# A change to a kernel

A Trainium2 kernel in raw Bass. Each change is traced through the code before it is run; then its result is given, and at the end why.

## The inputs

From the reference program:

~~~python
D_MODEL = 2048
BATCH = 1
SEQ = 256
DEPTH = 1
HEAD_DIM = 128
N_Q_HEADS = 8
N_KV_HEADS = 2
GQA_GROUP = N_Q_HEADS // N_KV_HEADS
ATTN_WIDTH = N_Q_HEADS * HEAD_DIM
KV_WIDTH = N_KV_HEADS * HEAD_DIM
WINDOW = 128
BLOCK = 128
SPAN = BLOCK + 2 * WINDOW
N_BUCKETS = 32
MAX_DISTANCE = 128
POOL_SIZES = (2, 4, 8, 16)
N_POOL_GROUPS = len(POOL_SIZES)
POOL_WIDTH = D_MODEL // 2
POOL_GROUP_WIDTH = POOL_WIDTH // N_POOL_GROUPS
SPLIT_WIDTHS = (ATTN_WIDTH, KV_WIDTH, KV_WIDTH, ATTN_WIDTH, POOL_WIDTH, POOL_WIDTH)
SPLIT_POINTS = tuple(int(s) for s in np.cumsum(SPLIT_WIDTHS)[:-1])
IN_WIDTH = int(sum(SPLIT_WIDTHS))
N_BRANCHES = 2
EPS = 1e-6
NEG_INF = -1e30
HEAD_DIM_A = 64
HQ_A = 16
HKV_A = 4
GQA_GROUP_2 = HQ_A // HKV_A
ROPE_THETA = 10000.0
H_B = 4
DK_B = D_MODEL // 2 // H_B
DV_B = D_MODEL // H_B
GK_RANK = 16
GK_NORMALIZER = 16.0
CHUNK = 64
D_FF = ((8 * D_MODEL // 3 + 255) // 256) * 256
CONV_WIDTH = 3
Q_A = HQ_A * HEAD_DIM_A
KV_A = HKV_A * HEAD_DIM_A
def setup_inputs(seed=0):
    out = dict(first_inputs(seed))
    for name, value in second_inputs(seed + 1).items():
        if name != "x":
            out[name + "_2"] = value
    return out
def setup_inputs(seed=0):
    import zlib
    import numpy as np
    out = dict(_drawn_inputs(seed))
    spreads = {}
    factors = {'rel_bias_table': 8.0,
     'pre_norm_g': 8.0,
     'post_norm_g': 8.0,
     'attn_sink': 8.0,
     'pool_scale': 8.0,
     'w_branch_attn': 4.642,
     'b_merge': 8.0,
     'mix_norm_pre_2': 5.105,
     'mix_norm_post_2': 8.0,
     'attn_sinks_2': 64.0,
     'b_gk_2': 4.331,
     'gla_norm_2': 8.0,
     'ffn_norm_pre_2': 21.434,
     'ffn_norm_post_2': 34.958,
     'conv_b_2': 21.545}
    for name, (base, spread) in spreads.items():
        noise = np.random.default_rng([zlib.crc32(name.encode()), seed]).standard_normal(out[name].shape)
        drawn = base * np.exp(spread * noise) if base else spread * noise
        out[name] = jnp.asarray(drawn.astype(out[name].dtype))
    for name, factor in factors.items():
        out[name] = (out[name] * factor).astype(out[name].dtype)
    return out
~~~

## The kernel

This version passes the check below. Parts that the changes do not touch are left out, as marked.

~~~python
from contextlib import ExitStack
import numpy as np
import concourse.bass as bass
from concourse import mybir
F32 = mybir.dt.float32
F32R = mybir.dt.float32r
I32 = mybir.dt.int32
ALU = mybir.AluOpType
ACT = mybir.ActivationFunctionType
AX = mybir.AxisListType
P = 128
T = 256
D = 2048
# ... lines 14 to 19 stand in the diff
HEADS1, KV1 = 8, 2
HEADS2, KV2, HD2 = 16, 4, 64
GH, DK, DV, CH = 4, 256, 512, 64
NC = T // CH
FF = 5632
FT = FF // P
POOLS = (2, 4, 8, 16)
PADW = 8
LINE = 512
def t5_bucket(rel):
    half, exact = 16, 8
# ... lines 31 to 67 left out
class Group:
    def __init__(self, w, col, step, slabs, operand, evac, tiles=QUAD, chunks=QUAD, bank0=0, **kw):
        self.w, self.col, self.step, self.slabs, self.operand, self.evac = w, col, step, slabs, operand, evac
        self.tiles, self.chunks, self.bank0, self.kw = tiles, chunks, bank0, kw
        self.cols = tiles * P
        self.size = chunks * self.cols
class Segment:
    def __init__(self, name, bodies, groups, hooks=None, late=None, mod=None, pre=(), post=()):
        self.name, self.bodies, self.groups, self.hooks, self.late = name, bodies, groups, hooks or {}, late or {}
        self.mod, self.pre, self.post = mod, pre, post
        self.slabs = sum(g.slabs for g in groups)
        self.tiles = sum(g.tiles for g in groups)
        self.list = [(g, s) for g in groups for s in range(g.slabs)]
def build(nc, A, out):
    ctx = ExitStack()
    with ctx:
        base = nc.sbuf_base + (-nc.sbuf_base) % 64
        KB = 1024
# ... lines 86 to 93 left out
        WST = at("w_stage", [P, 4, SLAB], F32, take(32 * KB))
# ... lines 95 to 100 left out
        PROJ = at("proj", [P, 60, T], F32, o_proj)
# ... lines 102 to 104 left out
        MST = at("mod_stage", [P, 2, D // 2], F32, o_mod)
# ... lines 106 to 117 left out
        COL = at("columns", [P, 680], F32, take(2720))
        MODV = at("mod_cols", [P, 9 * KT], F32, take(576))
        AFF = at("affine_cols", [P, 3 * KT], F32, take(192))
# ... lines 121 to 134 left out
        X = [psum(f"extra{m}") for m in range(4)]
        names = {}
        def sem(name):
            if name not in names:
                names[name] = ctx.enter_context(nc.semaphore(name))
            return names[name]
        resid = nc.dram_tensor("resid", [KT, P, T], F32, kind="Internal").ap()
# ... lines 142 to 149 left out
        col, packs, at_row, at_col = {}, [[]], 0, 0
# ... lines 151 to 160 left out
        NP = len(packs)
        pack_rows = [sum(n for _, _, n in p) for p in packs]
        ROWS = proj_tile("vector_rows", [P, NP, P], F32, 40)
        XTOK = proj_tile("x_tokens", [P, 2, D], F32, 0)
        XT0 = 16
        OHOT = proj_tile("onehot", [33, LINE], F32, 48)
        TABX = proj_tile("table_ext", [33, HEADS1], F32, 50)
        TABB = proj_tile("table_wide", [33, P], F32, 51)
        LINEB = proj_tile("line_rows", [P, 2, LINE], F32, 52)
        def vec_src(name):
            if name.startswith("conv_w") and name != "conv_w_2":
                return A["conv_w_2"][0, int(name[-1]), :].rearrange("(t p) -> t p", p=P)
            a = A[name]
            return a[0].rearrange("(t p) -> t p", p=P)
        w_in, w_merge = A["w_in"][0], A["w_merge"][0]
        w_in2 = A["w_in_2"][0]
        gp = lambda c, w=w_in, s=512, tile=None: Group(w, c, s, 4, "main", "proj", tile=c // P if tile is None else tile)
        attn_hooks = lambda o, a: {o + s: [(f"attn{s + 1}", a)] for s in range(4)}
        attn_late = lambda o, a: {o + 3: [("attn5", a)]}
        segs = []
# ... lines 181 to 185 left out
        segs[-1].groups[0].kw["tile_step"] = 12
        segs.append(Segment("gate_p1", 1, [gp(4096)], mod=(2, 2, 14), post=[("mod_end", 2), ("silu1", 0), ("v1", 0)]))
        for kv in range(2):
            arg = dict(blk=1, kv=kv, first=4 * kv)
            segs.append(Segment(f"merge{kv}", 4, [Group(w_merge, 2048 * kv, 512, 4, "main", "gate", bias=col["b_merge"] + 16 * kv,
                                                        slot=16 * kv)],
                                hooks=attn_hooks(0, arg), late=attn_late(0, arg), mod=(3, 2, 8 * kv), post=[("mod_end", 3)] if kv else []))
        segs.append(Segment("branch1", 4, [
            Group(A["w_branch_attn"][0], 0, 512, 2, "attn", "merge_a", n0=0),
            Group(A["w_branch_pool"][0], 0, 512, 2, "main", "merge_b", n0=0)], mod=(4, 2, 0), pre=[("poolmix", 0), ("prep_y", 1)]))
        segs.append(Segment("out1", 4, [Group(A["w_out"][0], 0, 512, 4, "main", "proj", tile=16)], mod=(4, 2, 8),
                            pre=[("prep_merged", 0)], post=[("mod_end", 4), ("resid", 0)]))
# ... lines 198 to 221 stand in the diff
                behind.update({0: [("conv", (1, -1, first))], 1: [("hid", (1, -1, first))]})
            segs.append(Segment(name, n, [Group(A["w_up_2"][0], 512 * first, 512, 4, "main", "ffn"),
                                          Group(A["w_up_2"][0], FF + 512 * first, 512, 4, "main", "ffn")], hooks=behind,
                                pre=[] if first else [("prep_h", 2)], post=[("last_hid", 0)] if first else []))
        for name, n, first in (("down", 3, 0), ("down_last", 1, 3)):
            segs.append(Segment(name, n, [Group(A["w_down_2"][0], P * (4 * first + j), 512, 4, "hid", "late", tiles=1,
                                                chunks=11, bank0=j, tile=4 * first + j) for j in range(4)],
                                post=[("resid", 2)] if first else []))
        s0 = t0 = m0 = g0 = n0 = b0 = 0
        for sg in segs:
# ... lines 232 to 239 left out
            n0 += sum(g.evac == "merge_b" for g in sg.groups) * sg.bodies
            assert sg.slabs % 4 == 0
        SLABS = s0
        MOD0_ROWS = 32
        mod_w = [(A["w_ada"][0], p) for p in range(3)] + [(A["w_mod_2"][0], p) for p in range(6)]
# ... lines 245 to 258 stand in the diff
            rows = sg.mod[1] if sg.mod else 0
            return {s: [r for r in range(rows) if r * sg.slabs // rows == s] for s in range(sg.slabs)} if rows else {}
        def repeat(eng, n, body):
            if n == 1:
                body(0)
            else:
                with eng.Fori(0, n) as i:
                    body(i)
        def positive(eng, s, value):
            if isinstance(value, int):
                if value > 0:
                    eng.wait_ge(s, value)
            else:
                eng.wait_ge(s, value)
        w_landed = [sem(f"slab_landed{s}") for s in range(4)]
        m_landed = [sem(f"mod_landed{s}") for s in range(2)]
        hi_made, lo_made, slab_used = sem("hi_made"), sem("lo_made"), sem("slab_used")
        bank_done, low_ready, evac_done = sem("bank_done"), sem("low_ready"), sem("evac_done")
        mod0_rows, mod_rows = sem("mod0_rows"), sem("mod_rows")
        macc_zero, mod_summed, modv_ready = sem("macc_zero"), sem("mod_summed"), sem("modv_ready")
        op_ready = sem("operand_ready")
        op_count = {}
        total = 0
        for name in ("prep_h0", "prep_y1", "prep_merged0", "prep_h1", "prep_y2", "prep_merged1", "prep_h2"):
            total += {"prep_y1": 2}.get(name, 4)
            op_count[name] = total
        seg_op = {"u0": ("prep_h0", 4), "branch1": ("prep_y1", 2), "out1": ("prep_merged0", 4), "gk": ("prep_h1", 4),
# ... lines 286 to 292 stand in the diff
        rden, probs_ready, pt_ready, pt_copied = sem("rden"), sem("probs_ready"), sem("pt_ready"), sem("pt_copied")
        av_ready, y_evac, y_hi, y_done = sem("av_ready"), sem("y_evac"), sem("y_hi"), sem("y_done")
        VTOK = proj_tile("v_tokens", [P, 2, T], F32, 10)
        KD = proj_tile("k_both_halves", [P, KV2, T], F32, 52)
        KB_ = proj_tile("k_head", [P, T], F32, 56)
        VS = proj_tile("v_head", [P, 2, HD2], F32, 57)
# ... lines 299 to 302 left out
        bias_cols = sem("bias_cols")
# ... lines 304 to 310 left out
        PU = proj_tile("pool_in", [P, 2, UPW], F32, 48)
# ... lines 312 to 335 left out
        ST = proj_tile("gla_state", [P, 2, DV], F32, 52)
# ... lines 337 to 343 stand in the diff
        xt_bank, xt_copied = sem("xt_bank"), sem("xt_copied")
        vec_t, vec_copied, c_ready = sem("vec_transposed"), sem("vec_copied"), sem("c_ready")
        line_col, line_mm, line_copied = sem("line_col"), sem("line_mm"), sem("line_copied")
        sq_ready, sq_used, sum_ready, x3_read, rs_ready = sem("sq_ready"), sem("sq_used"), sem("sum_ready"), sem("x3_read"), sem("rs_ready")
        scaled, affine, op_hi = sem("scaled"), sem("affine"), sem("operand_hi")
        r_scaled, new_x = sem("resid_scaled"), sem("new_x")
        pool_ready, pool_mixed, pool_out = sem("pool_ready"), sem("pool_mixed"), sem("pool_out")
        sg_made, sg_used, v_t, v_copied = sem("sigmoid_made"), sem("silu_made"), sem("v_transposed"), sem("v_copied")
        z_ready, z_copied, lnz, gcum = sem("z_ready"), sem("z_copied"), sem("lnz"), sem("gcum")
        sin_arg, sin_made, swapped, roped, k_dup = sem("sin_arg"), sem("sin_made"), sem("swapped"), sem("roped"), sem("k_dup")
        conv_in, conv_mid, conv_out = sem("conv_in"), sem("conv_mid"), sem("conv_out")
        conv_sig, ffn_gated, hid_val, hid_hi, hid_done = sem("conv_sig"), sem("ffn_gated"), sem("hid_val"), sem("hid_hi"), sem("hid_done")
        out_t, out_copied = sem("out_transposed"), sem("out_copied")
        gs = {k: sem("gla_" + k) for k in ("og_in", "vf", "vt", "vb", "diff", "exps", "qe", "ke", "dec", "qin", "diff2", "exp2", "ks",
                                           "kt", "ktok", "at", "atm", "o", "su", "st", "oev", "sq", "sum", "rt", "rs",
                                           "sig", "gate", "n1", "n2", "y")}
        after_norm = {0: "prep_h0", 1: None}
        def tiles_done(sg, i, m=0):
            return sg.tile0 + m + 1 + i * sg.tiles
        def tile_of(g, i, m):
            return g.kw["tile"] + m + i * g.kw.get("tile_step", QUAD)
# ... lines 365 to 377 left out
        def _(sp):
            def mod0(p, i, j):
                w, part = mod_w[p]
                n = 16 * p + 4 * i + j if isinstance(i, int) else i * 4 + (16 * p + j)
                if not isinstance(n, int) or n >= 4:
                    sp.wait_ge(mod0_rows, n - 3)
                src = w.rearrange("(c q) n -> c q n", q=P)[bass.ds(i * 4 + j, 1), :, part * D:(part + 1) * D]
                sp.dma_start(WST[:, j, :], src.squeeze(0)).then_inc(w_landed[j], 16)
            for j in range(4):
                mod0(0, 0, j)
            with sp.Fori(1, 4) as i:
                for j in range(4):
                    mod0(0, i, j)
# ... lines 391 to 420 stand in the diff
            nc.gpsimd.memset(SM[:, :], EPS).then_inc(const_set, 1)
            nc.gpsimd.memset(TABX[:, :], NEG).then_inc(line_set, 1)
            nc.gpsimd.memset(ROWS[:, :, :], 0.0).then_inc(vec_set, 1)
            nc.gpsimd.memset(MACC[:, :], 0.0).then_inc(macc_zero, 1)
            pool.dma_start(IDENT[:, :], A["k_ident"]).then_inc(start["const_in"], 16)
            pool.dma_start(SINK[:, 0:HEADS1], A["attn_sink"][0].partition_broadcast(P)).then_inc(start["const_in"], 16)
            pool.dma_start(SINK[:, HEADS1:], A["attn_sinks_2"][0].partition_broadcast(P)).then_inc(start["const_in"], 16)
            pool.dma_start(OHOT[:, :], A["k_onehot"]).then_inc(start["line_in"], 16)
            pool.wait_ge(line_set, 1)
            pool.dma_start(TABX[0:32, :], A["rel_bias_table"]).then_inc(start["line_in"], 16)
            pool.wait_ge(xt_copied, 8)
# ... lines 432 to 446 left out
            def stage(what, k):
                if what == "mod_end" and k < 8:
                    zero_acc(k)
                if what == "gla_gate":
                    pool.wait_ge(merge_tiles, 16)
                    pool.wait_ge(new_x, 4)
                    pool.dma_start(WGK[:, :], A["w_gk_up_2"][0]).then_inc(start["gk_in"], 16)
                    pool.dma_start(SCANM[:, :], A["k_scanmask"][0].partition_broadcast(P)).then_inc(start["gk_in"], 16)
                if what == "rope":
                    pool.wait_ge(gcum, 8)
                    pool.dma_start(PERM[:, :], A["k_perm"]).then_inc(start["rope_in"], 16)
                    pool.dma_start(INVF[:, :], A["k_invfreq"]).then_inc(start["rope_in"], 16)
                    pool.dma_start(POSI[:, :], A["positions_2"][0].partition_broadcast(P)).then_inc(start["rope_in"], 16)
                    pool.dma_start(BIAS[:, :, :].rearrange("q b n -> q (b n)"), A["k_mask2"]).then_inc(start["mask_in"], 16)
                if what == "resid":
                    if k < 2:
                        for j in range(4):
                            pool.wait_ge(new_x, 4 * k + j + 1)
                            pool.dma_start(resid[4 * j:4 * j + 4].rearrange("t q n -> q t n"),
                                           PROJ[:, 32 + 4 * j:36 + 4 * j, :]).then_inc(start["resid_stored"], 16)
# ... lines 467 to 482 left out
            for sg in segs:
# ... lines 484 to 488 left out
                    def body(i, sg=sg):
                        arg = sg.hooks[0][0][1]
                        u = unit(arg, i)
                        pool.wait_ge(start["lines_stored"], 16 * HEADS1)
                        pool.wait_ge(biased, u)
                        for b in range(2):
                            first = 255 - P * b
                            line = lines[bass.ds(u, 1), first:first + P * (LINE - 1)].squeeze(0)
                            pool.dma_start(BIAS[:, b, :], line.rearrange("(q k) -> q k", k=LINE - 1)[:, 0:T])\
                                .then_inc(bias_landed, 16)
                        store_gate(sg, sg.groups[0], i, 0)
# ... lines 500 to 508 left out
                    def body(i, sg=sg):
                        if sg.name == "gates2":
                            pool.wait_ge(gs["y"], i * 4)
                            pool.dma_start(OG[:, :, :], gates[1, bass.ds(i * 4 + 32, 4)].rearrange("t q n -> q t n"))\
                                .then_inc(gs["og_in"], 16)
                        for e, g in enumerate(sg.groups):
                            pool.wait_ge(evac_done, sg.tile0 + 4 * (e + 1) + i * sg.tiles)
                            slot = g.kw["slot"] + i * g.kw.get("slot_step", 4)
                            pool.dma_start(gates[1, bass.ds(slot, 4)].rearrange("t q n -> q t n"), GST[1][:, :, :])\
                                .then_inc(gate_stored, 16)
# ... lines 519 to 523 left out
                if sg.name in ("branch1", "branch2"):
# ... lines 525 to 529 left out
                    def body(i):
                        for n0_ in range(per):
                            n = i * per + n0_
                            pool.wait_ge(merge_tiles, (n + 4 * blk) * 4)
                            for half in range(2):
                                pool.dma_start(GL[:, half, :, :],
                                               gates[blk, bass.ds(n * 4 + 16 * half, 4)].rearrange("t q n -> q t n"))\
                                    .then_inc(gates_in, 16)
# ... lines 538 to 543 left out
        def _(act):
# ... lines 545 to 548 left out
                act.wait_ge(chain["act"], links[0])
            def activate(o, i_, f, **kw):
# ... lines 551 to 569 stand in the diff
                    return
                s1 = s + 1
                act.wait_ge(w_landed[s1 % 4], landed(sg, i, s1))
                g1 = sg.slab0 + s1 + i * sg.slabs
                positive(act, slab_used, g1 - 1)
                activate(WH[:, s1 % 2, 0:size], WST[:, s1 % 4, 0:size], ACT.Copy).then_inc(hi_made, 1)
            def evac_low(sg, i, g, e, m, t):
                if m == g.tiles - 1:
                    act.wait_ge(slab_used, sg.slab0 + sum(x.slabs for x in sg.groups[:e + 1]) + i * sg.slabs)
                else:
                    act.wait_ge(bank_done, sg.bank_base + sum(x.tiles - 1 for x in sg.groups[:e]) + m + 1 + i * sg.banks)
# ... lines 581 to 587 left out
            def norm(k, ready, src, src0):
# ... lines 589 to 598 left out
            def stage(what, k, sg):
# ... lines 600 to 651 left out
                if what == "v1" or what == "rope":
                    blk = 1 if what == "v1" else 2
# ... lines 654 to 669 left out
            def hook(name, arg, i):
                if name == "attn1":
                    u = unit(arg, i)
                    positive(act, scores_ready, u)
                    take_wait(30)
                    if arg["blk"] == 1:
                        q = PROJ[:, bass.ds(i + arg["first"], 1), :].squeeze(1)
# ... lines 677 to 687 stand in the diff
                    act.wait_ge(conv_out, b * 8 + 4)
                    activate(SG[:, :, :], CV[:, :, :], ACT.Sigmoid).then_inc(conv_sig, 1)
                if name == "hid":
# ... lines 691 to 693 left out
                    activate(HID[:, bass.ds(b * 4, 4), 0:T], CV[:, :, :], ACT.Copy).then_inc(hid_hi, 1)
                if name == "attn2":
# ... lines 696 to 698 left out
                    for a in range(nh):
                        for b in range(2):
# ... lines 701 to 707 stand in the diff
                if name == "attn4":
                    u = unit(arg, i)
                    act.wait_ge(pt_ready, u + 1)
                    positive(act, av_ready, u)
                    for a in range(n_heads(arg)):
                        ins = activate(PTS[:, a, :, :], X[2 + a][:, :].rearrange("q (b n) -> q b n", b=2), ACT.Copy)
                    ins.then_inc(pt_copied, 1)
# ... lines 715 to 740 left out
                if name == "gla7":
# ... lines 742 to 744 left out
                    activate(VF[:, :, :], PROJ[:, bass.ds(h * 4 + 28, 4), :], ACT.Square).then_inc(gs["sq"], 1)
                if name == "gla8":
                    h = i
                    act.wait_ge(gs["sum"], h + 1)
                    activate(RSH[:, :], X[0][:, 0:T], ACT.Sqrt, bias=EPSC, scale=1.0 / DV).then_inc(gs["rt"], 1)
                if name == "gla8":
                    h = i
# ... lines 752 to 758 stand in the diff
            for n, sg in enumerate(segs):
                for what, k in sg.pre:
                    stage(what, k, sg)
                def body(i):
                    s = 0
                    t = sg.tile0 + i * sg.tiles
                    for e, g in enumerate(sg.groups):
                        for q in range(g.slabs):
                            split_hi(sg, i, n, s)
                            for h in sg.hooks.get(s, ()):
                                hook(*h, i)
                            s += 1
                        if g.evac == "merge_a":
                            mg = sg.merge0 + g.kw["n0"] + i * (len(sg.groups) // 2)
                            act.wait_ge(gates_in, mg * 32 + 32)
                            activate(GL[:, :, :, :], GL[:, :, :, :], ACT.Sigmoid).then_inc(sig_ready, 1)
                        if "bias" in g.kw:
                            activate(BM[:, :], COL[:, bass.ds(i * 4 + g.kw["bias"], 4)], ACT.Copy).then_inc(bias_cols, 1)
                            act.wait_ge(bias_cols, i + (g.kw["slot"] // 4 + 1))
                        for m in range(g.tiles):
                            evac_low(sg, i, g, e, m, t + m)
                        t = t + g.tiles
                        for h in sg.late.get(s - 1, ()):
                            hook(*h, i)
# ... lines 783 to 786 left out
        def _(dve):
            links = [0]
            def link(ins):
                links[0] += 1
# ... lines 791 to 816 stand in the diff
                stt(MACC[:, :], WST[:, j, :], CSI[:, bass.ds(i * 4 + j, 1)], MACC[:, :], ALU.mult, ALU.add)\
                    .then_inc(mod0_rows, 1)
            def stage_mod_end(part):
                dve.wait_ge(mod_summed, part + 1)
                tt(MODV[:, part * KT:(part + 1) * KT], X[3][:, 0:KT], COL[:, mod_b[part]:mod_b[part] + KT], ALU.add)\
                    .then_inc(modv_ready, 1)
            dve.wait_ge(macc_zero, 1)
            dve.wait_ge(c_ready, 2)
# ... lines 825 to 831 left out
            def mod_row(sg, i, r):
                part, rows, first = sg.mod
                dve.wait_ge(macc_zero, part + 1)
                c = part_csi(part) + first + r
                for half in range(2):
                    n2 = sg.mod0 + 2 * r + half + i * (2 * rows)
# ... lines 838 to 989 left out
            def hook(name, arg, i):
# ... lines 991 to 1019 left out
                if name == "attn2":
# ... lines 1021 to 1025 left out
                    else:
                        dve.wait_ge(start["mask_in"], 16)
# ... lines 1028 to 1030 left out
                    dve.wait_ge(biased, u + 1)
                    nc.vector.tensor_reduce(MX[:, 0:2 * nh], SC[:, 0:nh, :, :].rearrange("q a b n -> q (a b) n"), AX.X,
# ... lines 1033 to 1039 stand in the diff
                if name == "attn3":
                    u = unit(arg, i)
# ... lines 1042 to 1052 left out
                if name == "attn5":
                    u = unit(arg, i)
                    dve.wait_ge(av_ready, u + 1)
                    if arg["blk"] == 1:
                        dve.wait_ge(sg_used, 1)
                        tt(YT[:, :], X[0][:, 0:T], PROJ[:, bass.ds(i + (12 + arg["first"]), 1), :].squeeze(1), ALU.mult)\
                            .then_inc(y_evac, 1)
# ... lines 1060 to 1066 stand in the diff
                v4 = lambda ap: ap.rearrange("q d (c n) -> q d c n", c=NC)
                if name == "gla0":
                    h = i
                    b = v4(PROJ[:, bass.ds(h * 2 + GB, 2), :])
                    positive(dve, gs["st"], h * 3)
# ... lines 1072 to 1171 left out
            for n, sg in enumerate(segs):
# ... lines 1173 to 1178 left out
                if sg.name == "up_first":
                    dve.wait_ge(start["resid_stored"], 128)
                    dve.wait_ge(op_ready, op_count["prep_h2"])
# ... lines 1182 to 1188 stand in the diff
                    t = sg.tile0 + i * sg.tiles
# ... lines 1190 to 1199 stand in the diff
                        t = t + g.tiles
                        for h in sg.late.get(s - 1, ()):
                            hook(*h, i)
                repeat(dve, sg.bodies, body)
                for what, k in sg.post:
                    stage(what, k, sg)
        @block.tensor
        def _(pe):
# ... lines 1208 to 1215 stand in the diff
            pe.wait_ge(start["x_in"], 16)
            pe.wait_ge(vec_copied, NP)
            for b in range(8):
                if b >= 4:
                    pe.wait_ge(xt_copied, b - 3)
# ... lines 1221 to 1223 left out
                ins.then_inc(xt_bank, 1)
            pe.wait_ge(xt_copied, 8)
            for h in range(HEADS1):
                pe.wait_ge(line_col, h + 1)
                if h >= 2:
                    pe.wait_ge(line_copied, h - 1)
                mm(X[h % 2][:, :], TABB[:, :], OHOT[:, :], start=True, stop=True).then_inc(line_mm, 1)
            pe.wait_ge(line_copied, HEADS1)
            def mod_end(part):
                if part < 2:
                    pe.wait_ge(mod0_rows, 16 * (part + 1))
# ... lines 1235 to 1242 stand in the diff
                for t in range(KT):
                    ins = mm(X[3][:, t:t + 1], MACC[:, t * P:(t + 1) * P], ONES[:, 0:1], start=True, stop=True)
                ins.then_inc(mod_summed, 1)
            def norm(k):
                positive(pe, x3_read, k)
# ... lines 1248 to 1254 left out
                ins.then_inc(sum_ready, 1)
            def stage(what, k, sg):
# ... lines 1257 to 1263 stand in the diff
                    for b in range(8):
                        half, c = b // 4, b % 4
# ... lines 1266 to 1281 left out
                if what in ("v1", "rope"):
                    blk = 1 if what == "v1" else 2
# ... lines 1284 to 1310 left out
            def hook(name, arg, i):
                if name == "attn1":
# ... lines 1313 to 1315 left out
                    for a in range(n_heads(arg)):
                        for b in range(2):
                            if arg["blk"] == 1:
                                q, k = QB[:, b * P:(b + 1) * P], PROJ[:, 8 + arg["kv"], :]
                            else:
                                q, k = QB[64 * a:64 * a + 64, b * P:(b + 1) * P], KB_[64 * a:64 * a + 64, :]
                            ins = mm(X[a][:, b * T:(b + 1) * T], q, k, start=True, stop=True)
                    ins.then_inc(scores_ready, 1)
                if name == "attn3":
                    u = unit(arg, i)
# ... lines 1326 to 1331 stand in the diff
                                ins = nc.tensor.transpose(X[2 + a][:, kb * T + b * P:kb * T + (b + 1) * P],
                                                          SC[:, a, b, kb * P:(kb + 1) * P], IDENT[:, :])
                    ins.then_inc(pt_ready, 1)
                if name == "attn4":
                    u = unit(arg, i)
                    pe.wait_ge(pt_copied, u + 1)
                    pe.wait_ge(v_copied, arg["blk"])
# ... lines 1339 to 1396 left out
                if name == "gla7":
                    h = i
                    pe.wait_ge(gs["sq"], h + 1)
# ... lines 1400 to 1408 stand in the diff
                if sg.name == "gates2":
                    pe.wait_ge(y_evac, 16)
                    pe.wait_ge(pt_copied, 16)
                    pe.wait_ge(modv_ready, 7)
                def body(i):
# ... lines 1414 to 1466 left out
    arrays, A = {}, {}
    for name, a in given.items():
        arrays[f"in_{name}"] = a
        A[name] = nc.dram_tensor(f"in_{name}", a.shape, mybir.dt.from_np(a.dtype), kind="ExternalInput").ap()
# ... lines 1471 to 1474 left out
~~~

## The check

Each version is built for the chip and then run in the instruction-level simulator with its race detector on. The run must end, and the outputs must be finite and agree with the reference within bounds. A version can fail by a data race, a semaphore race, a deadlock, NaN or inf, wrong values, a read of memory that it has not written, or a refusal by the build. The simulator fills memory that was never written with NaN and refuses most reads of bytes that still belong to an earlier tile. The race detector takes semaphore waits and drains, with what follows from them, as order. Queue order serves between TensorE's matmuls and transposes, except in the row-tile case below; on another engine it does not order a compute instruction's write after an earlier compute instruction's read, whatever the distance. It also counts as data races, when nothing orders them, two engines on one PSUM bank and 32-partition quadrant, reads included; two matmuls from different row tiles of one tiling mode into one bank and quadrant; and two Pool instructions in which different Q7 cores both read or both write the same 16 partitions, the cores being counted from each operand's start partition. A wait on an engine's compute instruction covers its earlier compute instructions. Most reads of SBUF or PSUM bytes last written under another tensor's name are refused, padding included.

## Change 1, to the kernel above

~~~diff
--- before.py
+++ after.py
@@ -14,6 +14,7 @@
 KT = D // P
 QUAD = 4
 SLAB = 2048
+LEAD = 3
 EPS = 1e-6
 NEG = -1e30
 W1 = 1024
@@ -198,24 +199,25 @@
         g2 = lambda c, t: Group(w_in2, c, 512, 4, "main", "proj", tile=t)
         segs.append(Segment("gk", 1, [Group(w_in2, 5632, 0, 4, "main", "proj", tiles=1, bank0=3, tile=59)],
                             pre=[("prep_h", 1)], post=[("gla_gate", 0)]))
-        segs.append(Segment("qkv2", 3, [g2(0, 0)], mod=(5, 4, 0), post=[("rope", 0)]))
-        segs.append(Segment("qkvb", 4, [Group(w_in2, 1536, 1024, 4, "main", "proj", tile=12, tile_step=8),
-                                        Group(w_in2, 2048, 1024, 4, "main", "proj", tile=16, tile_step=8)],
-                            hooks={**attn_hooks(0, dict(blk=2, half=0)), **attn_hooks(4, dict(blk=2, half=1))},
-                            late={**attn_late(0, dict(blk=2, half=0)), **attn_late(4, dict(blk=2, half=1))},
-                            mod=(5, 1, 12), post=[("mod_end", 5)]))
+        segs.append(Segment("qkv2", 3, [g2(0, 0)], mod=(5, 2, 0), post=[("rope", 0)]))
+        for name, kv0, mod in (("qkvb_a", 0, (5, 5, 6)), ("qkvb_b", 2, (6, 4, 0))):
+            pair = [dict(blk=2, kv=kv0, pair=2 * kv0 + half) for half in range(2)]
+            segs.append(Segment(name, 2, [Group(w_in2, 1536 + 1024 * kv0, 1024, 4, "main", "proj", tile=12 + 8 * kv0, tile_step=8),
+                                          Group(w_in2, 2048 + 1024 * kv0, 1024, 4, "main", "proj", tile=16 + 8 * kv0, tile_step=8)],
+                                hooks={**attn_hooks(0, pair[0]), **attn_hooks(4, pair[1])},
+                                late={**attn_late(0, pair[0]), **attn_late(4, pair[1])},
+                                mod=mod, post=[] if kv0 else [("mod_end", 5)]))
         segs.append(Segment("og", 4, [Group(w_in2, 5648, 512, 4, "main", "gate", slot=32)],
-                            mod=(6, 4, 0), post=[("mod_end", 6)]))
+                            mod=(6, 2, 8), post=[("mod_end", 6)]))
         segs.append(Segment("gates2", 4, [Group(w_in2, 7696, 1024, 4, "main", "gate", slot=0, slot_step=8),
                                           Group(w_in2, 8208, 1024, 4, "main", "gate", slot=4, slot_step=8)],
                             hooks={s: [(f"gla{s}", None)] for s in range(8)},
                             late={3: [("gla3d", None)], 7: [("gla8", None)]}, mod=(7, 4, 0), post=[("mod_end", 7)]))
         fa = lambda n: Group(A["w_branch_attn_2"][0], 512 * n, 1024, 2, "attn", "merge_a", n0=n)
         fb = lambda n: Group(A["w_branch_gla_2"][0], 512 * n, 1024, 4, "main", "merge_b", n0=n)
-        segs.append(Segment("branch2", 2, [fa(0), fb(0), fa(1), fb(1)], mod=(8, 8, 0), pre=[("prep_y", 2)],
-                            post=[("mod_end", 8)]))
-        segs.append(Segment("out2", 4, [Group(A["w_out_2"][0], 0, 512, 4, "main", "proj", tile=16)],
-                            pre=[("prep_merged", 1)], post=[("resid", 1)]))
+        segs.append(Segment("branch2", 2, [fa(0), fb(0), fa(1), fb(1)], mod=(8, 6, 0), pre=[("prep_y", 2)]))
+        segs.append(Segment("out2", 4, [Group(A["w_out_2"][0], 0, 512, 4, "main", "proj", tile=16)], mod=(8, 1, 12),
+                            pre=[("prep_merged", 1)], post=[("mod_end", 8), ("resid", 1)]))
         for name, n, first in (("up_first", 1, 0), ("up", 10, 1)):
             behind = {4: [("conv", (0, 0, first))], 5: [("gate", (0, 0, first))]}
             if first:
@@ -245,14 +247,7 @@
         mod_b = [col["b_ada"] + 16 * p for p in range(3)] + [col["b_mod_2"] + 16 * p for p in range(6)]
         def part_csi(part):
             return 0 if part < 3 else KT
-        x3 = {("mod", 0): 0, ("mod", 1): 1, ("norm", 0): 2}
         norm_of = {("prep_h", 0): 0, ("resid", 0): 1, ("prep_h", 1): 2, ("resid", 1): 3, ("prep_h", 2): 4, ("resid", 2): 5}
-        for sg in segs:
-            for what, k in list(sg.pre) + list(sg.post):
-                if what == "mod_end":
-                    x3[("mod", k)] = len(x3)
-                elif (what, k) in norm_of:
-                    x3[("norm", norm_of[(what, k)])] = len(x3)
         def landed(sg, i, s):
             return 16 * (MOD0_ROWS // 4 + sg.slab0 // 4 + s // 4 + 1) + i * (16 * (sg.slabs // 4))
         def mods_behind(sg):
@@ -286,7 +281,7 @@
                   "branch2": ("prep_y2", 4), "out2": ("prep_merged1", 4), "up_first": ("prep_h2", 4)}
         n_heads = lambda arg: 1 if arg["blk"] == 1 else 2
         def unit(arg, i):
-            return i + arg["first"] if arg["blk"] == 1 else i * 2 + (8 + arg["half"])
+            return i + arg["first"] if arg["blk"] == 1 else i * 2 + (8 + arg["pair"])
         scale_of = {1: 128 ** -0.5, 2: HD2 ** -0.5}
         bias_landed, q_staged, scores_ready = sem("bias_landed"), sem("q_staged"), sem("scores_ready")
         biased, row_max, neg_max, exps, expsum = sem("biased"), sem("row_max"), sem("neg_max"), sem("exps"), sem("expsum")
@@ -337,7 +332,7 @@
         OG = proj_tile("gla_out_gate", [P, 4, T], F32, 56)
         TRI = at("tri", [P, CH], I32, o_bias)
         OT = proj_tile("out_rows", [P, 2, D], F32, 0)
-        start = {k: sem(k) for k in ("x_in", "vec_in", "const_in", "line_in", "pool_in", "gk_in", "rope_in", "mask_in", "tri_in",
+        start = {k: sem(k) for k in ("x_in", "vec0_in", "vec_in", "const_in", "line_in", "pool_in", "gk_in", "rope_in", "mask_in", "tri_in",
                                      "x_t_stored", "lines_stored", "resid_stored", "resid_in", "out_stored")}
         chain = {k: sem(k + "_chain") for k in ("act", "dve", "pe")}
         const_set, line_set, vec_set = sem("const_set"), sem("line_set"), sem("vec_set")
@@ -391,30 +386,44 @@
             with sp.Fori(0, 4) as i:
                 for j in range(4):
                     mod0(1, i, j)
-            for sg in segs:
+            def load_slab(sg, i, di, s):
+                g, q = sg.list[s]
+                n = sg.slab0 + s + di * sg.slabs + i * sg.slabs
+                if isinstance(n, int) and n < 4:
+                    sp.wait_ge(mod0_rows, 29 + n)
+                else:
+                    sp.wait_ge(lo_made, n - 3)
+                src = g.w.rearrange("(c q) n -> q c n", q=P)[:, q * g.chunks:(q + 1) * g.chunks,
+                                                             bass.ds(i * g.step + (di * g.step + g.col), g.cols)]
+                sp.dma_start(WST[:, s % 4, 0:g.size].rearrange("q (c n) -> q c n", c=g.chunks), src)\
+                    .then_inc(w_landed[s % 4], 16)
+            def load_mod_row(sg, i, r):
+                part, rows, first = sg.mod
+                w, sub = mod_w[part]
+                n2 = sg.mod0 + 2 * r + i * (2 * rows)
+                for half in range(2):
+                    positive(sp, mod_rows, n2 + (half - 1))
+                    c0 = sub * D + half * (D // 2)
+                    src = w.rearrange("(c q) n -> c q n", q=P)[bass.ds(i * rows + (first + r), 1), :, c0:c0 + D // 2]
+                    sp.dma_start(MST[:, half, :], src.squeeze(0)).then_inc(m_landed[half], 16)
+            for s in range(LEAD):
+                load_slab(segs[0], 0, 0, s)
+            for n, sg in enumerate(segs):
                 behind = mods_behind(sg)
-                def body(i):
-                    for s, (g, q) in enumerate(sg.list):
-                        n = sg.slab0 + s + i * sg.slabs
-                        if isinstance(n, int) and n < 4:
-                            sp.wait_ge(mod0_rows, 29 + n)
-                        else:
-                            sp.wait_ge(lo_made, n - 3)
-                        src = g.w.rearrange("(c q) n -> q c n", q=P)[:, q * g.chunks:(q + 1) * g.chunks,
-                                                                     bass.ds(i * g.step + g.col, g.cols)]
-                        sp.dma_start(WST[:, s % 4, 0:g.size].rearrange("q (c n) -> q c n", c=g.chunks), src)\
-                            .then_inc(w_landed[s % 4], 16)
+                def body(i, last=False):
+                    for s in range(sg.slabs):
+                        s3 = s + LEAD
+                        if s3 < sg.slabs:
+                            load_slab(sg, i, 0, s3)
+                        elif not last:
+                            load_slab(sg, i, 1, s3 - sg.slabs)
+                        elif n + 1 < len(segs):
+                            load_slab(segs[n + 1], 0, 0, s3 - sg.slabs)
                         for r in behind.get(s, ()):
-                            part, rows, first = sg.mod
-                            w, sub = mod_w[part]
-                            n2 = sg.mod0 + 2 * r + i * (2 * rows)
-                            for half in range(2):
-                                positive(sp, mod_rows, n2 + (half - 1))
-                                c0 = sub * D + half * (D // 2)
-                                src = w.rearrange("(c q) n -> c q n", q=P)[bass.ds(i * rows + (first + r), 1), :,
-                                                                           c0:c0 + D // 2]
-                                sp.dma_start(MST[:, half, :], src.squeeze(0)).then_inc(m_landed[half], 16)
-                repeat(sp, sg.bodies, body)
+                            load_mod_row(sg, i, r)
+                if sg.bodies > 1:
+                    repeat(sp, sg.bodies - 1, body)
+                body(sg.bodies - 1, last=True)
         @block.gpsimd
         def _(pool):
             nc.gpsimd.memset(ONES[:, :], 1.0).then_inc(const_set, 1)
@@ -551,19 +560,31 @@
                 return nc.scalar.activation(o, i_, f, **kw)
             def take_wait(c):
                 activate(SM[:, c:c + 1], EPSC, ACT.Copy)
-            act.dma_start(XTOK[:, :, :], A["x"][0].rearrange("(b q) n -> q b n", q=P)).then_inc(start["x_in"], 16)
             act.wait_ge(vec_set, 1)
             for n, pack in enumerate(packs):
                 for name, r0, rows in pack:
-                    act.dma_start(ROWS[r0:r0 + rows, n, :], vec_src(name)).then_inc(start["vec_in"], 16)
-            act.wait_ge(vec_copied, 1)
-            activate(AFF[:, 0:2 * KT], COL[:, 0:2 * KT], ACT.Sigmoid).then_inc(c_ready, 1)
+                    act.dma_start(ROWS[r0:r0 + rows, n, :], vec_src(name)).then_inc(start["vec_in" if n else "vec0_in"], 16)
+                if n == 0:
+                    act.dma_start(XTOK[:, :, :], A["x"][0].rearrange("(b q) n -> q b n", q=P)).then_inc(start["x_in"], 16)
+            for n in range(NP):
+                c0 = sum(pack_rows[:n])
+                act.wait_ge(vec_t, n + 1)
+                activate(COL[:, c0:c0 + pack_rows[n]], X[n % 2][:, 0:pack_rows[n]], ACT.Copy).then_inc(vec_copied, 1)
+                if n == 0:
+                    act.wait_ge(vec_copied, 1)
+                    activate(AFF[:, 0:2 * KT], COL[:, 0:2 * KT], ACT.Sigmoid).then_inc(c_ready, 1)
             for b in range(8):
-                if b % 2:
-                    act.wait_ge(xt_bank, b + 1)
-                    act.wait_ge(xt_copied, b)
-                    activate(PROJ[:, XT0 + 2 * b:XT0 + 2 * b + 2, :], X[b % 4][:, :].rearrange("q (t n) -> q t n", t=2),
-                             ACT.Copy).then_inc(xt_copied, 1)
+                act.wait_ge(xt_bank, b + 1)
+                activate(PROJ[:, XT0 + 2 * b:XT0 + 2 * b + 2, :], X[b % 4][:, :].rearrange("q (t n) -> q t n", t=2),
+                         ACT.Copy).then_inc(xt_copied, 1)
+            act.wait_ge(start["line_in"], 32)
+            for h in range(HEADS1):
+                positive(act, line_mm, h)
+                activate(TABB[:, :], TABX[:, h:h + 1].broadcast_to([33, P]), ACT.Copy).then_inc(line_col, 1)
+                act.wait_ge(line_mm, h + 1)
+                if h >= 2:
+                    act.wait_ge(start["lines_stored"], 16 * (h - 1))
+                activate(LINEB[:, h % 2, :], X[h % 2][:, :], ACT.Copy).then_inc(line_copied, 1)
             def split_hi(sg, i, n, s):
                 size = ahead(n, s)
                 if not size:
@@ -677,11 +698,11 @@
                     else:
                         act.wait_ge(k_dup, 8)
                         act.wait_ge(v_copied, 2)
-                        q = PROJ[:, bass.ds(i * 2 + arg["half"], 1), :].squeeze(1)
-                        activate(KB_[:, :], KD[:, bass.ds(i, 1), :].squeeze(1), ACT.Copy)
+                        q = PROJ[:, bass.ds(i * 2 + arg["pair"], 1), :].squeeze(1)
+                        activate(KB_[:, :], KD[:, bass.ds(i + arg["kv"], 1), :].squeeze(1), ACT.Copy)
                         positive(act, av_ready, u)
                         take_wait(36)
-                        activate(VS[:, :, :], VTOK[:, :, bass.ds(i * HD2, HD2)], ACT.Copy)
+                        activate(VS[:, :, :], VTOK[:, :, bass.ds(i * HD2 + HD2 * arg["kv"], HD2)], ACT.Copy)
                     activate(QB[:, :], q, ACT.Copy, scale=scale_of[arg["blk"]]).then_inc(q_staged, 1)
                 if name == "gate":
                     b = i + (arg[1] + arg[2])
@@ -701,7 +722,7 @@
                             c = 2 * a + b
                             activate(SC[:, a, b, :], SC[:, a, b, :], ACT.Exp, bias=NEGM[:, c:c + 1],
                                      accum_out=ROWSUM[:, c:c + 1])
-                        s0_ = i + arg["first"] if arg["blk"] == 1 else i * 4 + (HEADS1 + 2 * arg["half"] + a)
+                        s0_ = i + arg["first"] if arg["blk"] == 1 else i * 4 + (HEADS1 + 2 * arg["pair"] + a)
                         ins = activate(ESINK[:, 2 * a:2 * a + 2], NEGM[:, 2 * a:2 * a + 2], ACT.Exp,
                                        bias=SINK[:, bass.ds(s0_, 1)])
                     ins.then_inc(exps, 1)
@@ -752,7 +773,7 @@
                     act.wait_ge(gs["og_in"], h * 16 + 16)
                     activate(VF[:, :, :], OG[:, :, :], ACT.Sigmoid).then_inc(gs["sig"], 1)
             def unit_tile(arg, i):
-                return i + arg["first"] if arg["blk"] == 1 else i * 2 + arg["half"]
+                return i + arg["first"] if arg["blk"] == 1 else i * 2 + arg["pair"]
             stage("prep_h", 0, segs[0])
             act.wait_ge(w_landed[0], 16 * (MOD0_ROWS // 4 + 1))
             activate(WH[:, 0, :], WST[:, 0, :], ACT.Copy).then_inc(hi_made, 1)
@@ -791,26 +812,8 @@
                 ins.then_inc(chain["dve"], 1)
                 dve.wait_ge(chain["dve"], links[0])
             tt, ts, stt = nc.vector.tensor_tensor, nc.vector.tensor_scalar, nc.vector.scalar_tensor_tensor
-            for n in range(NP):
-                c0 = sum(pack_rows[:n])
-                dve.wait_ge(vec_t, n + 1)
-                nc.vector.tensor_copy(COL[:, c0:c0 + pack_rows[n]], X[n % 2][:, 0:pack_rows[n]]).then_inc(vec_copied, 1)
             dve.wait_ge(c_ready, 1)
             tt(CSI[:, :], COL[:, 0:2 * KT], AFF[:, 0:2 * KT], ALU.mult).then_inc(c_ready, 1)
-            for b in range(8):
-                if b % 2 == 0:
-                    dve.wait_ge(xt_bank, b + 1)
-                    positive(dve, xt_copied, b)
-                    nc.vector.tensor_copy(PROJ[:, XT0 + 2 * b:XT0 + 2 * b + 2, :],
-                                          X[b % 4][:, :].rearrange("q (t n) -> q t n", t=2)).then_inc(xt_copied, 1)
-            dve.wait_ge(start["line_in"], 32)
-            for h in range(HEADS1):
-                positive(dve, line_mm, h)
-                nc.vector.tensor_copy(TABB[:, :], TABX[:, h:h + 1].broadcast_to([33, P])).then_inc(line_col, 1)
-                dve.wait_ge(line_mm, h + 1)
-                if h >= 2:
-                    dve.wait_ge(start["lines_stored"], 16 * h)
-                nc.vector.tensor_copy(LINEB[:, h % 2, :], X[h % 2][:, :]).then_inc(line_copied, 1)
             def mod0(p, i, j):
                 dve.wait_ge(w_landed[j], 16 * (4 * p + 1) + i * 16)
                 positive(dve, mod0_rows, 16 * p + j + i * 4)
@@ -1033,7 +1036,7 @@
                                             ALU.max).then_inc(row_max, 1)
                     dve.wait_ge(row_max, u + 1)
                     for a in range(nh):
-                        s0_ = i + arg["first"] if arg["blk"] == 1 else i * 4 + (HEADS1 + 2 * arg["half"] + a)
+                        s0_ = i + arg["first"] if arg["blk"] == 1 else i * 4 + (HEADS1 + 2 * arg["pair"] + a)
                         ins = ts(NEGM[:, 2 * a:2 * a + 2], MX[:, 2 * a:2 * a + 2], SINK[:, bass.ds(s0_, 1)], -1.0,
                                  ALU.max, ALU.mult)
                     ins.then_inc(neg_max, 1)
@@ -1060,7 +1063,7 @@
                         c = i + arg["first"]
                     else:
                         nc.vector.tensor_copy(YT[:, :], X[0][:, 0:T]).then_inc(y_evac, 1)
-                        c = i * 2 + arg["half"]
+                        c = i * 2 + arg["pair"]
                     dve.wait_ge(y_hi, u + 1)
                     tt(OPA[:, bass.ds(c, 1), T:2 * T], YT[:, :].unsqueeze(1), OPA[:, bass.ds(c, 1), 0:T].bitcast(F32),
                        ALU.subtract).then_inc(y_done, 1)
@@ -1182,7 +1185,7 @@
                     nc.vector.memset(UP[:, :, 0:2], 0.0)
                 if sg.name == "u0":
                     dve.wait_ge(start["x_t_stored"], 16)
-                if sg.name == "qkvb":
+                if sg.name == "qkvb_a":
                     dve.wait_ge(start["resid_stored"], 64)
                 def body(i):
                     s = 0
@@ -1190,10 +1193,10 @@
                     for e, g in enumerate(sg.groups):
                         for q in range(g.slabs):
                             split_lo(sg, i, n, s)
+                            for h in sg.hooks.get(s, ()):
+                                hook(*h, i)
                             for r in behind.get(s, ()):
                                 mod_row(sg, i, r)
-                            for h in sg.hooks.get(s, ()):
-                                hook(*h, i)
                             s += 1
                         for m in range(g.tiles):
                             evac(sg, i, g, e, m, t + m)
@@ -1208,8 +1211,11 @@
             mm = nc.tensor.matmul
             pe.wait_ge(start["const_in"], 48)
             pe.wait_ge(const_set, 2)
-            pe.wait_ge(start["vec_in"], 16 * sum(len(p) for p in packs))
             for n in range(NP):
+                if n:
+                    pe.wait_ge(start["vec_in"], 16 * sum(len(p) for p in packs[1:]))
+                else:
+                    pe.wait_ge(start["vec0_in"], 16 * len(packs[0]))
                 if n >= 2:
                     pe.wait_ge(vec_copied, n - 1)
                 nc.tensor.transpose(X[n % 2][:, 0:P], ROWS[:, n, :], IDENT[:, :]).then_inc(vec_t, 1)
@@ -1235,8 +1241,10 @@
                 else:
                     pe.wait_ge(mod_rows, 32 * (part - 1))
                 positive(pe, modv_ready, part)
-                positive(pe, x3_read, (0, 0, 1, 1, 1, 3, 3, 3, 3)[part])
+                pe.wait_ge(x3_read, (1, 1, 1, 1, 1, 3, 3, 3, 3)[part])
                 if part == 5:
+                    pe.wait_ge(pt_copied, 12)
+                if part == 6:
                     pe.wait_ge(pt_copied, 16)
                 if part == 7:
                     pe.wait_ge(gs["oev"], 4)
@@ -1257,7 +1265,7 @@
                 if what == "mod_end":
                     mod_end(k)
                 if what in ("prep_h", "resid"):
-                    pe.wait_ge(modv_ready, {("prep_h", 0): 2, ("resid", 0): 5, ("prep_h", 1): 5, ("resid", 1): 9,
+                    positive(pe, modv_ready, {("prep_h", 0): 0, ("resid", 0): 5, ("prep_h", 1): 5, ("resid", 1): 9,
                                             ("prep_h", 2): 9, ("resid", 2): 9}[(what, k)])
                     norm(norm_of[(what, k)])
                 if what == "resid" and k == 2:
@@ -1326,6 +1334,8 @@
                     pe.wait_ge(probs_ready, u + 1)
                     pe.wait_ge(v_copied, arg["blk"])
                     positive(pe, pt_copied, u)
+                    if arg["blk"] == 2 and arg["kv"]:
+                        pe.wait_ge(modv_ready, 6)
                     for a in range(n_heads(arg)):
                         for kb in range(2):
                             for b in range(2):
@@ -1400,9 +1410,9 @@
                     for m in range(4):
                         ins = mm(X[0][:, 0:T], ONES[:, :], VF[:, m, :], start=(m == 0), stop=(m == 3))
                     ins.then_inc(gs["sum"], 1)
+            stage("prep_h", 0, segs[0])
             mod_end(0)
             mod_end(1)
-            stage("prep_h", 0, segs[0])
             for n, sg in enumerate(segs):
                 for what, k in sg.pre:
                     stage(what, k, sg)
~~~

### Trace

1. The diff, in order.
 - `LEAD = 3` is a new constant.
 - `qkvb` becomes `qkvb_a` and `qkvb_b`, with `pair` in place of `half`. The mod rows of parts 5, 6 and 8 are spread again, and `mod_end` 8 moves to `out2`.
 - The `x3` dictionary is removed.
 - `unit` uses `pair`, and `vec0_in` is added.
 - SP loads slabs three steps ahead (`WST`, `MST`, `lo_made`, `mod0_rows`).
 - The prelude copies (`COL`, transposed x, `TABB`, `LINEB`) go from DVE to ACT, and the `lines_stored` threshold changes.
 - The attention hooks use `pair` and `kv`, and DVE runs hooks before `mod_row`.
 - PE gets a split `vec_in` wait, new X[3] waits, and norm 0 ahead of `mod_end` 0 and 1.

2. Mod row counts. Part 5 takes 3*2 = 6 rows in `qkv2` and 2*5 = 10 from row 6 in `qkvb_a`, which makes 16. Part 6 takes 2*4 = 8 and 4*2 = 8 from row 8. Part 8 takes 2*6 = 12 and 4*1 from row 12. All reach 16, so `32 * (part - 1)` is 128 for part 5 and 224 for part 8, as PE waits.

3. Units. For `kv0=0` the pairs are 0 and 1: i=0 gives units 8 and 9, i=1 gives 10 and 11. For `kv0=2` the pairs are 4 and 5, giving 12 to 15. The sink index at `kv0=2`, i=0, first pair is 8+8+a = 16+a, the old value for i=2. Query tile `i * 2 + pair` runs 0 to 7. Weight columns start at 1536+2048 for `qkvb_b`, and tiles at 28; both equal the old third trip. `KD` and `VTOK` add `kv`. These close.

4. X[3] with the split. Can `mod_end(5)` overwrite a transposed probability tile? PE waits `pt_copied` 12, so units through 11 are out of X[3]. Unit 12's transposes wait `modv_ready` 6, which DVE raises after reading X[3] for part 5. Part 6 waits `pt_copied` 16. DVE and PE both run the stage in `qkvb_a`'s post list, before `qkvb_b`, so no cycle appears.

5. Norm 0 first. X[3] last held x transpose b=7, and PE waits `xt_copied` 8 before the line matmuls. `mod_end(0)` then waits `x3_read` 1. Could the reader of X[3] be held behind `mod_end`? The lines that raise `x3_read` are left out; ACT has its own `norm` and calls `stage("prep_h", 0, segs[0])` before its loop, and nothing printed puts that behind `modv_ready`. Part 1 needs `modv_ready` 1. `resid` 0 needs 5, which is parts 0 to 4, already issued. No hang is shown.

6. SP lead. Slabs 0, 1, 2 wait `mod0_rows` 29, 30, 31, and slab 3 waits 32 if `u0` has one body; its definition is left out, but the old integer test needed the same. Slab n later waits `lo_made` n-3, as before. The slot is `s % 4`, and segment slab counts are multiples of 4, so crossing a segment keeps the slot. With a loop of bodies-1 trips, `di=1` adds one step and one slab count; the final body takes an integer i and loads the next segment's slabs 0 to 2. At step s, SP has issued slab s+3 before the rows of step s. DVE's split at step s needs slabs already issued, so a row waiting for `mod_rows` holds no needed slab. Closed.

7. Hooks before `mod_row` only swap two independent DVE parts. `mod_row` depends on SP and on the accumulator being cleared, and the cleared part belongs to an earlier segment.

8. Vector and x prelude. Pack 0 has its own `vec0_in`, and the other packs wait the full total of `vec_in`. So a partial count of DMAs in flight is never read there. ACT copies `COL`, and the sigmoid waits `vec_copied` 1. DVE's `c_ready` 1 covers that copy. X[n%2] reuse waits `vec_copied` n-1, and the x banks wait `xt_copied` b-3. ACT may read PSUM and write SBUF. These close.

9. Line loop, matmul side. `TABB` is rewritten after `line_mm` h, and PE's bank X[h%2] waits `line_copied` h-1. `TABX` is read after `line_in` 32, both DMAs. Closed.

10. Line loop, store side. `LINEB[:, h % 2, :]` is read by the store of line h, whose DMA counts on `lines_stored` (its total is `16 * HEADS1`). The old wait before the copy at h was `16 * h`: all h stores issued so far, so only the full count could meet it. The new wait is `act.wait_ge(start["lines_stored"], 16 * (h - 1))`.
 - h=0 and h=1: no wait. ACT raises `line_copied` to 1, then 2, which allows stores 0 and 1.
 - h=2: the wait is for 16, while up to 32 increments may be in flight. Slot 0 is rewritten, which needs store 0 finished.
 - h=4: the wait is for 48 out of a possible 64; store 2 must be finished while store 3 may be running.
 - h=7: the wait is for 96 out of 112.

11. Can store 1 supply the 16 that should mean store 0? The Trainium skill page on DMA says that a transfer spreads over engines that finish independently, and that two DMAs in flight on one semaphore let the later one's completions fill the earlier one's count. It also says that placing both on the same queue is not a substitute for waiting on the first one's completion. So 16 at h=2 can come from a mix of both stores' increments, while store 0 still reads slot 0.

12. Does something else order store 1 after store 0? PE's `line_mm` for h=1 depends on `line_col` alone, and h=2 on `line_copied` 1; neither depends on a store. The Pool lines that issue the stores are left out. A Pool wait for each previous store would close this, but none is printed, and the old `16 * h` wait made one unnecessary from h=2 on. Stores 0 and 1 already had no ACT or DVE wait between them. The suspicion stands on the printed lines.

13. Weighing. The segment split, X[3] order and lookahead close. The `lines_stored` wait is the one place where a count below the total of issued DMAs guards one buffer of two. It should be met in the prelude, first at h=2, as a wait that either store's increments can satisfy; the overwrite of `LINEB` beside a running store is the data race behind it. The forecast is a semaphore race, with a data race next and a hidden Pool wait as the way to a pass.

Verdict before the run: it fails with a semaphore race (chance of passing: 30 in 100).

### Result

The version failed with a semaphore race.

~~~text
SemaphoreRace: Activation (I-2129) waits for semaphore $152 lines_stored >= 16, which can be met by Pool (I-1774) (incremented it to 16) and also by Pool (I-1776) (incremented it to 32): on hardware the wait may pass after either.
~~~

## Trying a fix

Steps 10 and 11 found it: Activation's `lines_stored` >= 16 is the h=2 wait, and Pool's I-1774 and I-1776 are likely stores 0 and 1. The repair must count every store already allowed, `16 * h`; separate semaphores per slot would need Pool lines that are left out.

~~~diff
--- before.py
+++ after.py
@@ -584,5 +584,5 @@
                 act.wait_ge(line_mm, h + 1)
                 if h >= 2:
-                    act.wait_ge(start["lines_stored"], 16 * (h - 1))
+                    act.wait_ge(start["lines_stored"], 16 * h)
                 activate(LINEB[:, h % 2, :], X[h % 2][:, :], ACT.Copy).then_inc(line_copied, 1)
             def split_hi(sg, i, n, s):
~~~

At each h from 2, only stores 0 to h-1 can have been released, so `16 * h` needs them all; store h follows the wait through `line_copied`. Those stores need only earlier copies, so no cycle appears. The copies stay on ACT. What remains is a second fault in the left-out parts, such as a buffer shared with part 8's rows now in `out2`. Chance of passing: 77 in 100.

The patched version passed the check.

The run confirms that the printed wait was the only fault the check meets; the patched version was not run on a chip. The patch cures the fault: `16 * h` proves the slot's reader finished. It gives up the overlap of row h's copy with store h-1, which uses the other slot. The rest of the change stays. That store h waits for `line_copied` rests on left-out Pool lines.

## Why change 1 failed

The deciding rule is in the Trainium skill's DMA page: two DMAs in flight on one semaphore let the later one's completions fill the earlier one's count, so, where nothing orders the stores, only the full total of the stores released proves that a given one has finished. Before the change, DVE's wait for `16 * h` asked for that total. By that page a chip could be harmed as well, a row being overwritten while its store still reads it; not run.

The trace in hindsight. The forecast was right. Steps 10 and 11 decided it, and they hold. Step 12 left one doubt on the unprinted Pool lines, whether Pool waits between stores; the message settles that nothing orders the first two stores enough for this wait, since it finds the wait open to both. Steps 5 and 6 rested partly on left-out lines (those that raise `x3_read`, the definition of `u0`); the patched version keeps that code and passes the check.

To carry over. When a change lowers a wait on a semaphore shared by several DMAs, compare the new threshold with the total of all DMAs that can have been issued by then; a smaller value does not say which of them finished, unless the increments it leaves out are ordered after the ones it counts.
